# A change to a kernel

A Trainium2 kernel in raw Bass. Each change is traced through the code before it is run; then its result is given, and at the end why.

## The inputs

From the reference program:

~~~python
D_MODEL = 1024
BATCH = 1
SEQ = 512
DEPTH = 2
DEC_BATCH = 8
DEC_SEQ = 8
PAST_LEN = 4096
PAGE_SIZE = 128
N_MIXERS = 2
N_A_LAYERS = (DEPTH + 1) // 2
N_B_LAYERS = DEPTH // 2
HEAD_SIZE = 64
RWKV_HEADS = D_MODEL // HEAD_SIZE
DECAY_LORA = 64
AAA_LORA = 64
GATE_LORA = 128
GN_EPS = 6.4e-4
CONV_WIDTH = 31
LN_EPS = 1e-5
N_KEYS = 128
N_EXPERTS = N_KEYS * N_KEYS
PEER_HEADS = 8
PEER_TOPK = 16
PEER_DQ = 256
PEER_DK_HALF = PEER_DQ // 2
PEER_BLOCK = 128
RMS_EPS = 1e-6
kernel_name = "rwkv7_conformerconv_peer_hybrid_step"
_drawn_inputs = setup_inputs
def setup_inputs(seed: int = 0) -> dict:
    key = jax.random.key(seed)
    ks = iter(jax.random.split(key, 64))
    f32 = jnp.float32
    nrm = lambda shape, scale: jax.random.normal(next(ks), shape, f32) * scale
    D, A, Bn = D_MODEL, N_A_LAYERS, N_B_LAYERS
    H, N = RWKV_HEADS, HEAD_SIZE
    return {
        "x_prompt": nrm((BATCH, SEQ, D), 1.0),
        "x_sample": nrm((DEC_BATCH, DEC_SEQ, D), 1.0),
        "state_wkv": nrm((A, DEC_BATCH, H, N, N), 0.5),
        "state_shift": nrm((A, DEC_BATCH, D), 1.0),
        "state_conv": nrm((Bn, DEC_BATCH, CONV_WIDTH - 1, D), 0.5),
        "rwkv_mu": jax.random.uniform(next(ks), (A, 6, D), f32),
        "rwkv_w_rkv": nrm((A, 3, D, D), D ** -0.5),
        "rwkv_w0": nrm((A, D), 0.5) - 1.0,
        "rwkv_w1": nrm((A, D, DECAY_LORA), D ** -0.5),
        "rwkv_w2": nrm((A, DECAY_LORA, D), 0.5 * DECAY_LORA ** -0.5),
        "rwkv_a0": nrm((A, D), 0.1),
        "rwkv_a1": nrm((A, D, AAA_LORA), D ** -0.5),
        "rwkv_a2": nrm((A, AAA_LORA, D), 0.5 * AAA_LORA ** -0.5),
        "rwkv_g1": nrm((A, D, GATE_LORA), D ** -0.5),
        "rwkv_g2": nrm((A, GATE_LORA, D), GATE_LORA ** -0.5),
        "rwkv_k_k": 0.85 + nrm((A, D), 0.05),
        "rwkv_k_a": 1.0 + nrm((A, D), 0.05),
        "rwkv_r_k": nrm((A, H, N), 0.1),
        "rwkv_ln_w": 1.0 + nrm((A, D), 0.05),
        "rwkv_ln_b": nrm((A, D), 0.01),
        "rwkv_w_o": nrm((A, D, D), D ** -0.5),
        "conv_w_pw1": nrm((Bn, D, 2 * D), D ** -0.5),
        "conv_b_pw1": nrm((Bn, 2 * D), 0.01),
        "conv_w_dw": nrm((Bn, CONV_WIDTH, D), CONV_WIDTH ** -0.5),
        "conv_b_dw": nrm((Bn, D), 0.01),
        "conv_ln_g": 1.0 + nrm((Bn, D), 0.05),
        "conv_ln_b": nrm((Bn, D), 0.01),
        "conv_w_pw2": nrm((Bn, D, D), D ** -0.5),
        "conv_b_pw2": nrm((Bn, D), 0.01),
        "norm_mix": 1.0 + nrm((DEPTH, D), 0.05),
        "norm_ffn": 1.0 + nrm((DEPTH, D), 0.05),
        "peer_w_q": nrm((DEPTH, D, PEER_HEADS * PEER_DQ), D ** -0.5),
        "peer_sub_keys": nrm((DEPTH, PEER_HEADS, 2, N_KEYS, PEER_DK_HALF), PEER_DK_HALF ** -0.5),
        "peer_u": nrm((DEPTH, N_EXPERTS, D), D ** -0.5),
        "peer_v": nrm((DEPTH, N_EXPERTS, D), PEER_HEADS ** -0.5),
        "norm_final": 1.0 + nrm((D,), 0.05),
    }
def setup_inputs(seed=0):
    import zlib
    import numpy as np
    out = dict(_drawn_inputs(seed))
    spreads = {}
    factors = {'rwkv_ln_b': 2.774,
     'conv_b_pw1': 4.516,
     'conv_b_dw': 3.308,
     'conv_ln_b': 4.989,
     'conv_b_pw2': 3.636}
    for name, (base, spread) in spreads.items():
        noise = np.random.default_rng([zlib.crc32(name.encode()), seed]).standard_normal(out[name].shape)
        drawn = base * np.exp(spread * noise) if base else spread * noise
        out[name] = __import__('jax').numpy.asarray(drawn.astype(out[name].dtype))
    for name, factor in factors.items():
        out[name] = (out[name] * factor).astype(out[name].dtype)
    return out
~~~

## The kernel

This version passes the check below. Parts that the changes do not touch are left out, as marked.

~~~python
import concourse.bass as bass
from concourse import mybir
from contextlib import ExitStack
import numpy as np
F32 = mybir.dt.float32
U32 = mybir.dt.uint32
ALU = mybir.AluOpType
ACT = mybir.ActivationFunctionType
AX = mybir.AxisListType
P = 128
D = 1024
C = D // P
T = 512
SB, ST = 8, 8
NS = SB * ST
N = T + NS
HALF = N // 2
NB = T // P
HD = 64
TAPS = 31
PAST = TAPS - 1
HEADS, TOPK, NKEYS = 8, 16, 128
# ... lines 23 to 29 left out
 NMIX0, NMIX1, NFFN0, NFFN1, NFIN, TAP0) = (0, 6, 7, 8, 9, 10, 11, 12, 13, 14, 15, 16, 17, 18,
                                            19, 20, 21, 22, 23, 24)
NPAR = TAP0 + TAPS
class Steps:
    def __init__(self, sem, names, start=0, a_pass_ahead=False):
        self.sem, self.names, self.next = sem, list(names), 0
        self.start = len(self.names) if a_pass_ahead else start
    def value(self, name, i=0):
        return i * len(self.names) + (self.start + self.names.index(name) + 1)
    def all_before(self, i):
        return i * len(self.names) + self.start
    def before(self, name, i):
        assert self.start == len(self.names)
        return i * len(self.names) + (self.names.index(name) + 1)
    def begin(self, engine):
        assert self.start and self.next == 0
        engine.sem_inc(self.sem, self.start)
    def at(self, name):
        assert self.names[self.next] == name, (name, self.names[self.next])
        self.next = (self.next + 1) % len(self.names)
        return self.sem
class Region:
    def __init__(self, tensor, at=0):
        self.tensor, self.at = tensor, at
    def cut(self, *shape, parts=P, dtype=F32):
        n = int(np.prod(shape))
        view = self.tensor[0:parts, self.at:self.at + n]
        self.at += n
        assert self.at <= self.tensor.shape[1], (self.at, self.tensor.shape)
        if dtype != F32:
            view = view.bitcast(dtype)
        if len(shape) == 2:
            view = view.rearrange("p (a b) -> p a b", b=shape[1])
        if len(shape) == 3:
            view = view.rearrange("p (a b c) -> p a b c", b=shape[1], c=shape[2])
        return view
def halves(view):
    return view.rearrange("p (a b) -> p a b", b=HALF)
def of_banks(psum, bank, parts=slice(0, P)):
    return psum[parts, bank:bank + 2, 0:HALF]
def unsq(view, axis, n):
# ... lines 71 to 76 stand in the diff
    stored = K.sem(f"{n}_stored")
    sq = [K.small[:, 0:N], K.small[:, N:2 * N]]
    root, inv = K.small[:, 2 * N:3 * N], K.small[:, 3 * N:4 * N]
    with nc.Block() as block:
        @block.scalar
        def _(act):
# ... lines 83 to 94 stand in the diff
                    last = pe.matmul(K.ps[:, h, 0:HALF], K.ones, sq[c % 2][:, h * HALF:(h + 1) * HALF],
                                     start=c == 0, stop=c == C - 1)
# ... lines 97 to 102 stand in the diff
            for c in range(C):
                dve.scalar_tensor_tensor(out=out[:, c, :], in0=K.x[:, c, :],
                                                    scalar=K.par[:, gain, c:c + 1], in1=inv,
                                                    op0=ALU.mult, op1=ALU.mult).then_inc(dve_s.at(f"scaled{c}"), 1)
        @block.sync
        def _(sp):
            for buffer, source, loaded in ahead:
                sp.dma_start(buffer, source).then_inc(loaded, 16)
            if store is not None:
                for c in range(C):
                    sp.wait_ge(dve_s.sem, dve_s.value(f"scaled{c}"))
# ... lines 114 to 137 stand in the diff
    with nc.Block() as block:
        @block.sync
        def _(sp):
            sp.wait_ge(rows_ready, 1)
            sp.dma_start(I["o_shift"], new_shift).then_inc(stored, 16)
            sp.wait_ge(stored, 16)
        @block.vector
        def _(dve):
            dve.wait_ge(loaded, 32)
            hs, xs = (v[:, :, T:N].rearrange("p c (b t) -> p c b t", t=ST) for v in (h, xx))
            dve.tensor_tensor(xx[:, :, 1:T], h[:, :, 0:T - 1], h[:, :, 1:T], ALU.subtract)
            dve.tensor_scalar(xx[:, :, 0:1], h[:, :, 0:1], -1.0, None, ALU.mult)
            dve.tensor_tensor(xs[:, :, :, 0], shift, hs[:, :, :, 0], ALU.subtract)
            for c in range(C):
# ... lines 152 to 180 stand in the diff
            act.activation(new_shift[:, :, 0:1], h[:, :, T - 1:T], ACT.Copy)
            act.activation(new_shift[:, :, 1:], h[:, :, T:N].rearrange("p c (b t) -> p c b t", t=ST)[:, :, :, ST - 1],
# ... lines 183 to 194 stand in the diff
    dead_at = R.at
# ... lines 196 to 203 stand in the diff
    L, L_low = R.cut(2, NB, HD), R.cut(2, NB, HD)
    XY = [R.cut(2, 2 * P)]
    R.cut(3, P)
    x_end = R.at
    XT, XTd = R.cut(2, NB, P), R.cut(2, NB, HD)
    g_at = R.at
    G, RB, RK = (R.cut(2, NB, P) for _ in range(3))
    g_s = [f(), f()]
    bon = [None, f()]
    state, s_state = R.cut(P), R.cut(SB, P)
# ... lines 214 to 227 left out
    sc_state, s_tmp = [Q3.cut(P) for _ in range(2)], Q3.cut(P)
    r_tok, u_tok = Q3.cut(P), Q3.cut(P)
    bon[0], y_s = Q3.cut(N), Q3.cut(N)
    assert Q3.at <= X_EARLY * N
# ... lines 232 to 239 stand in the diff
        for i in range(C):
            for x in steps:
                n = i + x.startswith("+") - x.startswith("-")
# ... lines 243 to 256 stand in the diff
                  + "+k0 R0 +w0 +a0 s_tok +w1 +a1 U0 s_y1 R1 U1 +k1 s_y2 R2 U2 +exps +r0 +n1 +n0".split()
                  + "R3 U3 +r1 s_U +v0 Y +v1 ysq sd".split()))
    dve_s = Steps(K.sem("wkv_dve"), passes("logs kf kk rk factors",
                  ["bonus"] + [f"{x}{e}" for x in ("maskLT", "level0_") for e in range(2)]
# ... lines 261 to 264 left out
    pool_s = Steps(K.sem("wkv_pool"), passes("", ["s_copies"]
                   + [f"co{l}_{e}" for l in range(1, LEVELS - 1) for e in range(2)] + ["XT_sides"]))
    assert NB == 4 and SLEVELS == 3
    ps = K.ps
# ... lines 269 to 271 left out
    of_half = lambda h: slice(h * HALF, (h + 1) * HALF)
# ... lines 273 to 282 left out
    with nc.Block() as block:
        @block.sync
        def _(sp):
            weight = (1, 0, 2)
            def load_state(i):
                for e in range(2):
                    q = of_head(e)
                    sp.dma_start(s_state[q, :, q], I["state"][i, q]).then_inc(state_loaded, 16)
            def store_s_state(i):
                sp.wait_ge(dve_s.sem, dve_s.value(f"s_state.{i}"))
# ... lines 293 to 308 stand in the diff
                    sp.dma_start(prm, I["cpar"][i + 1]).then_inc(prm_loaded, 16)
                    sp.wait_ge(pe_s.sem, pe_s.value(f"g.{i}"))
                    sp.dma_start(low2, I["low2"][i + 1]).then_inc(low_loaded, 16)
                else:
                    for j, name in enumerate(("k1", "r1")):
                        sp.wait_ge(pe_s.sem, pe_s.value(f"{name}.{i}"))
                        sp.dma_start(K.w[j], I["w_o"][j]).then_inc(wo_loaded[j], 16)
# ... lines 316 to 319 left out
                sp.wait_ge(dve_s.sem, dve_s.value(f"state{NB - 1}.{i}"))
                for e in range(2):
                    q = of_head(e)
                    sp.dma_start(I["o_wkv_p"][i, q], state[q, q]).then_inc(p_stored, 16)
            sp.wait_ge(dve_s.sem, dve_s.value(f"y.{C - 1}"))
            sp.dma_start(K.x[:, X_EARLY:C, :], I["x"][:, X_EARLY:C, :]).then_inc(x_back, 16)
            store_s_state(C - 1)
            sp.dma_start(K.x[:, 0:X_EARLY, :], I["x"][:, 0:X_EARLY, :]).then_inc(x_back, 16)
# ... lines 328 to 330 left out
        def _(pe):
            def project(n, src, j, h, name):
                for k in range(C):
                    last = pe.matmul(ps[:, 2 + h, 0:HALF], K.w[j][:, k, :], src[:, k, of_half(h)], start=k == 0, stop=k == C - 1)
                    if k == C - 1:
                        last.then_inc(pe_s.at(f"{name}{h}.{n}"), 1)
# ... lines 337 to 353 stand in the diff
                pe.wait_ge(wl[1], n * 16 + 16)
                yield from project(n, xm[0], 1, 0, "r")
                pe.wait_ge(act_s.sem, act_s.value(f"k1.{n}"))
                norm_sums(n, 1)
                yield
                pe.wait_ge(act_s.sem, act_s.value(f"r0.{n}"))
                norm_sums(n, 0)
                yield
                pe.wait_ge(act_s.sem, act_s.value(f"n1.{n}"))
                yield from project(n, xm[0], 1, 1, "r")
                pe.wait_ge(wl[2], n * 16 + 16)
                pe.wait_ge(act_s.sem, act_s.value(f"n0.{n}"))
                yield from project(n, xm[2], 2, 0, "v")
                pe.wait_ge(act_s.sem, act_s.value(f"r1.{n}"))
                yield from project(n, xm[2], 2, 1, "v")
            def small_gram(i, name, left, right, bank, tiles):
                for b in range(NB):
                    for j, left_half, right_half, at_col in tiles:
                        for e in range(2):
                            col = slice(at_col + b * HD, at_col + (b + 1) * HD)
                            last = pe.matmul(ps[of_head(j), bank[e], col], left[of_head(e), block_half(b, left_half)],
                                             right[of_head(e), block_half(b, right_half)], start=True, stop=True)
                            if b == NB - 1 and j == 1 and at_col == tiles[-1][3]:
                                last.then_inc(pe_s.at(f"gram_{name}{e}.{i}"), 1)
            def tokens(i, name, src, bank):
# ... lines 379 to 386 stand in the diff
                    for _ in range(count):
                        next(ahead, None)
                if i:
                    pe.wait_ge(dve_s.sem, dve_s.value(f"s_y.{i - 1}"))
                for h in range(2):
                    last = pe.matmul(ps[:, 4 + h, 0:HALF], low2[:, 1, :], hid_g[:, of_half(h)], start=True, stop=True)
                last.then_inc(pe_s.at(f"g.{i}"), 1)
                pe.wait_ge(act_s.sem, act_s.value(f"v1.{i}"))
# ... lines 395 to 402 left out
                bank = {("G", 0): 0, ("G", 1): 1, ("RB", 0): 2, ("RB", 1): 6, ("RK", 0): 3, ("RK", 1): 7}
# ... lines 404 to 461 left out
                def rows_R(b):
                    t = slice(b * P, (b + 1) * P)
                    if b:
                        pe.wait_ge(dve_s.sem, dve_s.value(f"state{b - 1}.{i}"))
# ... lines 466 to 478 left out
                def rows_Y_S(b):
# ... lines 480 to 486 left out
                    last.then_inc(pe_s.at(f"Y{b}.{i}"), 1)
# ... lines 488 to 541 left out
                pe.wait_ge(state_loaded, i * 32 + 32)
# ... lines 543 to 571 left out
                pe.wait_ge(act_s.sem, act_s.value(f"Y.{i}"))
# ... lines 573 to 583 left out
                for h in range(2):
                    last = pe.matmul(ps[:, h, 0:HALF], K.headones, ysq[:, of_half(h)], start=True, stop=True)
                last.then_inc(pe_s.at(f"var.{i}"), 1)
        @block.scalar
        def _(act):
            def decay_and_rate(n, h):
                act.wait_ge(pe_s.sem, pe_s.value(f"wa{h}.{n}"))
# ... lines 591 to 608 stand in the diff
                    act.activation(e_pos, cum, ACT.Exp, scale=-KAPPA)
                if part == 1:
                    act.activation(e_neg, cum, ACT.Exp, scale=KAPPA)
                if part == 2:
# ... lines 613 to 628 stand in the diff
                n, more = i + 1, i < C - 1
                act.wait_ge(pe_s.sem, pe_s.value(f"g.{i}"))
                act.activation(halves(g_s[i % 2]), of_banks(ps, 4), ACT.Copy).then_inc(act_s.at(f"g.{i}"), 1)
                for e, bank in enumerate((6, 7)):
                    act.wait_ge(pe_s.sem, pe_s.value(f"gram_L{e}.{i}"))
                    act.activation(L[:, e], by_block(ps[:, bank, 0:NB * HD]), ACT.Copy)
                    act.activation(L_low[HD:P, e], by_block(ps[HD:P, bank, NB * HD:2 * NB * HD]), ACT.Copy).then_inc(act_s.at(f"gram_L{e}.{i}"), 1)
                for l in range(1, LEVELS):
                    for g in range(2):
                        act.wait_ge(pe_s.sem, pe_s.value(f"y{l}_{g}.{i}"))
                        f = slice(0, P + HD if l < LEVELS - 1 else 2 * P)
                        act.activation(XY[g][:, :, f], ps[:, 4 * g:4 * g + 2, f], ACT.Copy).then_inc(act_s.at(f"y{l}_{g}.{i}"), 1)
                    if l <= 3:
                        j, bank, name = ((2, 6, "tok_v"), (0, 7, "tok_b"), (1, 6, "tok_k"))[l - 1]
                        act.wait_ge(pe_s.sem, pe_s.value(f"{name}.{i}"))
                        act.activation(ptok[:, j], by_block(ps[:, bank, :]), ACT.Copy).then_inc(act_s.at(f"{name}.{i}"), 1)
                def rows_R(b):
                    act.wait_ge(pe_s.sem, pe_s.value(f"R{b}.{i}"))
                    act.activation(r_tok, ps[:, 0, 0:P], ACT.Copy).then_inc(act_s.at(f"R{b}.{i}"), 1)
                def rows_U(b):
                    act.wait_ge(pe_s.sem, pe_s.value(f"U{b}.{i}"))
                    act.activation(u_tok, ps[:, 0, P:2 * P], ACT.Copy).then_inc(act_s.at(f"U{b}.{i}"), 1)
# ... lines 651 to 656 left out
                if more:
                    act.wait_ge(prm_loaded, n * 16 + 16)
# ... lines 659 to 663 left out
                act.activation(stok, ps[:, 4, 0:2 * P].rearrange("p (j f) -> p j f", f=P), ACT.Copy).then_inc(act_s.at(f"s_tok.{i}"), 1)
# ... lines 665 to 688 left out
                act.activation(su_tok, ps[0:NS, 7, 0:P], ACT.Copy).then_inc(act_s.at(f"s_U.{i}"), 1)
                if more:
                    value(n, 0)
                act.wait_ge(pe_s.sem, pe_s.value(f"Y{NB - 1}.{i}"))
                act.activation(y_s[:, 0:T], ps[:, 1, :], ACT.Copy).then_inc(act_s.at(f"Y.{i}"), 1)
# ... lines 694 to 696 left out
                act.activation(ysq, yc, ACT.Square).then_inc(act_s.at(f"ysq.{i}"), 1)
                act.wait_ge(pe_s.sem, pe_s.value(f"var.{i}"))
                act.activation(halves(sd), of_banks(ps, 0), ACT.Sqrt, bias=K.eps[:, 1:2], scale=1.0 / HD).then_inc(act_s.at(f"sd.{i}"), 1)
# ... lines 700 to 705 stand in the diff
                dve.wait_ge(prm_loaded, n * 16 + 16)
                dve.tensor_copy(ln[:, n % 2], prm[:, LN_W:LN_W + 2])
                dve.wait_ge(act_s.sem, act_s.value(f"w1.{n}"))
                dve.tensor_tensor_scan(cum, K.reset, sg, 0.0, ALU.mult, ALU.add)
                dve.drain()
                blocks = cum[:, 0:T].rearrange("p (b t) -> p b t", t=P)
                seqs = cum[:, T:N].rearrange("p (b t) -> p b t", t=ST)
                dve.tensor_copy(sc[:, 0:NB], blocks[:, :, P // 2 - 1])
                dve.tensor_copy(sc[:, NB:2 * NB], blocks[:, :, P - 1])
                dve.tensor_copy(sc[:, 3 * NB:3 * NB + SB], seqs[:, :, ST - 1])
                dve.drain()
                tt(sc[:, 2 * NB:3 * NB], sc[:, NB:2 * NB], sc[:, 0:NB], ALU.subtract)
                tt(blocks, blocks, unsq(sc[:, 0:NB], 2, P), ALU.subtract)
# ... lines 719 to 725 stand in the diff
            def reciprocal(view, part):
                at = slice(part * N // 4, (part + 1) * N // 4)
                dve.reciprocal(view[:, at], view[:, at])
            def norm_floor(n):
                dve.wait_ge(act_s.sem, act_s.value(f"n0.{n}"))
                ts(nrm, nrm, 1e-12, None, ALU.max)
                dve.drain()
            def unit_key(n):
                dve.drain()
                stt(out=kk, in0=k_s, scalar=prm[:, K_K:K_K + 1], in1=nrm, op0=ALU.mult, op1=ALU.mult).then_inc(dve_s.at(f"kk.{n}"), 1)
            def bonus_terms(n):
                dve.wait_ge(act_s.sem, act_s.value(f"r1.{n}"))
                stt(out=rk, in0=r_s, scalar=prm[:, R_K:R_K + 1], in1=kf, op0=ALU.mult, op1=ALU.mult).then_inc(dve_s.at(f"rk.{n}"), 1)
            def make_factors(n):
                dve.wait_ge(act_s.sem, act_s.value(f"exps.{n}"))
# ... lines 741 to 781 left out
            for i in range(C):
                n, more = i + 1, i < C - 1
                behind = last_norm(i - 1) if i else iter(())
                dve.wait_ge(act_s.sem, act_s.value(f"v1.{i}"))
                dve.wait_ge(pe_s.sem, pe_s.value(f"bonus.{i}"))
                tt(halves(bon[i % 2]), of_banks(ps, 2), halves(v_s), ALU.mult).then_inc(dve_s.at(f"bonus.{i}"), 1)
                for e in range(2):
                    dve.wait_ge(pe_s.sem, pe_s.value(f"gram_LT{e}.{i}"))
                    tt(XTd[:, e], by_block(ps[:, 4 + e, 0:NB * HD]), unsq(lev(0, 1), 1, NB), ALU.mult).then_inc(dve_s.at(f"maskLT{e}.{i}"), 1)
                dve.drain()
                for e in range(2):
                    tt(XTd[:, e], XTd[:, e], unsq(K.ident2, 1, NB), ALU.add).then_inc(dve_s.at(f"level0_{e}.{i}"), 1)
                banks = {("G", 0): 0, ("G", 1): 1, ("RB", 0): 2, ("RB", 1): 6, ("RK", 0): 3, ("RK", 1): 7}
                for name, dst, mask in (("G", G, K.m_before), ("RB", RB, K.m_upto), ("RK", RK, K.m_upto)):
                    for e in range(2):
                        dve.wait_ge(pe_s.sem, pe_s.value(f"gram_{name}{e}.{i}"))
                        tt(dst[:, e], by_block(ps[:, banks[name, e], :]), unsq(mask, 1, NB), ALU.mult).then_inc(dve_s.at(f"gram{name}{e}.{i}"), 1)
# ... lines 799 to 801 left out
                for l in range(1, LEVELS):
                    for g in range(2):
                        dve.wait_ge(pe_s.sem, pe_s.value(f"dXT{l}_{g}.{i}"))
                        if l < LEVELS - 1:
                            rows = later(XTd[:, :, 2 * g:2 * g + 2].rearrange("p e b f -> p e (b f)"), l)
                            tt(rows, rows, packed(ps[:, 4 * g:4 * g + 2, D_AT:D_AT + HD], l), ALU.add).then_inc(dve_s.at(f"XT{l}_{g}.{i}"), 1)
# ... lines 808 to 813 left out
                def update_state(b):
# ... lines 815 to 823 left out
                    last.then_inc(dve_s.at(f"state{b}.{i}"), 1)
# ... lines 825 to 848 left out
                tt(sXT, sXT, ps[0:NS, 4, 0:2 * NS].rearrange("p (e f) -> p e f", f=NS), ALU.add).then_inc(dve_s.at(f"s_X2.{i}"), 1)
# ... lines 850 to 857 left out
                tt(sr_tok, s_rows[0:NS, :], ps[0:NS, 4, 0:P], ALU.add).then_inc(dve_s.at(f"s_RT.{i}"), 1)
# ... lines 859 to 869 left out
                dve.tensor_copy(y_s[:, T:N], ps[:, 4, 0:NS]).then_inc(dve_s.at(f"s_y.{i}"), 1)
# ... lines 871 to 874 left out
                stt(out=halves(yc), in0=of_banks(ps, 0), scalar=-1.0 / HD, in1=halves(y_s),
                    op0=ALU.mult, op1=ALU.add).then_inc(dve_s.at(f"yc.{i}"), 1)
# ... lines 877 to 879 left out
                for h in range(2):
                    hb = slice(4 * h, 4 * h + 4)
                    last = tt(s_prod[:, hb, :], ps[:, 6 + h, :].rearrange("p (b f) -> p b f", f=P), unsq(K.headones, 1, 4), ALU.mult)
                last.then_inc(dve_s.at(f"s_prod.{i}"), 1)
            dve.drain()
            for _ in last_norm(C - 1):
# ... lines 886 to 891 stand in the diff
                pool.wait_ge(act_s.sem, act_s.value(f"v1.{i}"))
                pool.tensor_copy(s_vv, unsq(v_s[:, T:N], 1, 2)).then_inc(pool_s.at(f"s_copies.{i}"), 1)
                for l in range(1, LEVELS - 1):
                    for g in range(2):
# ... lines 896 to 911 left out
def retrieval_and_conv(nc, K, I, wo_loaded, x_back):
# ... lines 913 to 926 left out
    R = Region(K.arena)
# ... lines 928 to 944 left out
    part = R.cut(2, TOPK)
    idx = R.cut(4, TOPK, dtype=U32)
    neg_max, gate, share, gate_sum, gate_inv = R.cut(4), R.cut(4, TOPK), R.cut(4, TOPK), R.cut(4), R.cut(4)
# ... lines 948 to 961 left out
    wl = [K.sem(f"w_q{j}") for j in range(2)]
# ... lines 963 to 965 left out
    ask_pe, ask_act = Steps(K.sem("ask_pe"), asked), Steps(K.sem("ask_act"), asked)
# ... lines 967 to 998 left out
    pe_b, act_b, dve_b = Steps(K.sem("bg_pe"), pe_names), Steps(K.sem("bg_act"), act_names), Steps(K.sem("bg_dve"), dve_names)
    last_out = ("n0A", "n0B", "n1A", "n1B")
    ps = K.ps
    BANK = (5, 6)
# ... lines 1003 to 1023 left out
    with nc.Block() as block:
        @block.sync
        def _(sp):
            tick = Tick()
            def load_query(q):
# ... lines 1029 to 1031 left out
                for j in range(2):
                    if q == 0:
                        sp.wait_ge(pe_b.sem, pe_b.value(f"wA.product{C - 2 + j}"))
                    sp.dma_start(K.w9[j], I["w_q"][p // 2, 2 * head + j]).then_inc(wl[j], 16)
            def conv_loads(n, half, t):
                past, loads = half * 2 * C, [0, 0]
                for c in range(C):
# ... lines 1039 to 1043 left out
                    for j in range(2):
                        sp.dma_start(wb[j], I["w_pw1"][2 * c + j]).then_inc(bl[j], 16)
                    if half:
# ... lines 1047 to 1049 left out
                        sp.dma_start(uss[c % 2][:, :, 0:PAST], I["state_conv"][c]).then_inc(small[c % 2], 16)
# ... lines 1051 to 1056 left out
                for c in range(C):
# ... lines 1058 to 1060 left out
                    sp.dma_start(wb[c % 2], I["w_pw2"][c]).then_inc(bl[c % 2], 16)
            def output_loads(t):
                for c in range(C):
# ... lines 1064 to 1066 left out
                    sp.dma_start(wb[c % 2], I["w_o"][c]).then_inc(bl[c % 2], 16)
            def store(n, c):
                sp.wait_ge(dve_b.sem, dve_b.value(f"{n}.glu{c}"))
                sp.dma_start(I["o_conv_p"][c], ups[c % 2][:, 2 * P:2 * P + PAST]).then_inc(stored, 16)
                sp.dma_start(I["o_conv_s"][c], uss[c % 2][:, :, ST:ST + PAST]).then_inc(stored, 16)
            def store_y(n, half, at):
                yield from tick.until(at)
                for c in range(C):
                    sp.wait_ge(dve_b.sem, dve_b.value(f"{n}.out{c}"))
                    sp.dma_start(I["o_y"][:, c, cols(half)], h[half][:, c, :]).then_inc(out_stored, 16)
# ... lines 1077 to 1084 left out
            for c in range(2, C):
                sp.wait_ge(pe_b.sem, pe_b.value(f"wA.product{c - 2}"))
                sp.dma_start(K.w[c % 2], I["w_o"][c]).then_inc(wo_loaded[c % 2], 16)
# ... lines 1088 to 1116 left out
        def _(pe):
            tick = Tick()
            def query(q, j, piece):
                p, head = PASSES[q]
                half = p % 2
                if piece == 0:
                    pe.wait_ge(wl[j], 16 * q + 16)
# ... lines 1124 to 1174 left out
            def to_tokens(n, half, at, norm_name):
                yield from tick.until(at)
                pe.wait_ge(dve_b.sem, dve_b.value(f"{norm_name}.out{C - 1}"))
                for i, u in enumerate(UNITS[half]):
                    for e in range(2):
# ... lines 1180 to 1185 left out
                        for c in range(4):
                            src = h[half][:, 4 * e + c, of_unit(u)[1]] if u < NB else twice[:, 4 * e + c, :]
# ... lines 1188 to 1201 left out
            def linear(n, half, at, src, weights, loaded, before):
                for c in range(C):
# ... lines 1204 to 1206 left out
                    pe.wait_ge(loaded[c % 2], 16 * (before + c // 2) + 16)
# ... lines 1208 to 1212 left out
            def conv(n, half, t):
                w = WIDTH[half]
                gate = ps[:, 5, w:2 * w] if half == 0 else ps[:, 6, 0:w]
                total = ps[:, 6 if half == 0 else 4, 0:w]
                part = ps[:, 5 + half, 0:2 * P]
# ... lines 1218 to 1312 left out
        def _(act):
# ... lines 1314 to 1369 left out
            def norm(n, half, at, x_ready):
# ... lines 1371 to 1376 left out
                act.activation(root[:, 0:WIDTH[half]], ps[:, 5, 0:WIDTH[half]], ACT.Sqrt, bias=K.eps[:, 0:1],
                               scale=1.0 / D).then_inc(act_b.at(f"{n}.root"), 1)
# ... lines 1379 to 1391 left out
            def conv(n, half, t):
                w = WIDTH[half]
                gate_in = ps[:, 5, w:2 * w] if half == 0 else ps[:, 6, 0:w]
                part = ps[:, 5 + half, 0:2 * P]
# ... lines 1396 to 1412 left out
                for c in range(C):
                    yield from tick.until(t["ln"] + 4 + c // 2)
                    act.wait_ge(dve_b.sem, dve_b.value(f"{n}.centred{c}"))
                    act.activation(h[half][:, c, :], cv[half][:, c, :], ACT.Square).then_inc(act_b.at(f"{n}.square{c}"), 1)
                yield from tick.until(t["ln"] + 10)
                act.wait_ge(pe_b.sem, pe_b.value(f"{n}.varied{C - 1}"))
                act.activation(root[:, 0:w], ps[:, 5, 0:w], ACT.Sqrt, bias=K.eps[:, 2:3], scale=1.0 / D).then_inc(act_b.at(f"{n}.root"), 1)
                for c in range(C):
                    yield from tick.until(t["ln"] + 14 + c // 2)
                    act.wait_ge(dve_b.sem, dve_b.value(f"{n}.scaled{c}"))
                    act.activation(cv[half][:, c, :], cv[half][:, c, :], ACT.Silu, bias=K.par[:, CLN_B, c:c + 1],
                                   scale=K.par[:, CLN_G, c:c + 1]).then_inc(act_b.at(f"{n}.silu{c}"), 1)
# ... lines 1425 to 1479 left out
        def _(dve):
# ... lines 1481 to 1530 left out
            def weigh(s):
# ... lines 1532 to 1535 left out
                if SEQ[s][2] < NB:
                    ts(share[:, b, :], gate[:, b, :], gate_inv[:, b:b + 1], None, ALU.mult).then_inc(shared, 1)
# ... lines 1538 to 1563 left out
            def linear(n, half, at, bias=None):
                for c in range(C):
                    yield from tick.until(at + 3 * c + 4)
                    dve.wait_ge(pe_b.sem, pe_b.value(f"{n}.product{c}"))
                    if n == "wA" and c == 0:
                        dve.wait_ge(x_back, 32)
                    dst = K.x[:, c, cols(half)]
                    add = 0.0 if bias is None else K.par[:, bias, c:c + 1]
                    stt(out=dst, in0=ps[:, BANK[c % 2], 0:WIDTH[half]], scalar=add, in1=dst,
                        op0=ALU.add, op1=ALU.add).then_inc(dve_b.at(f"{n}.into_x{c}"), 1)
            def flush(n, half, at):
                for i, u in enumerate(UNITS[half]):
                    for e in range(2 if u < NB else 1):
# ... lines 1577 to 1579 left out
                        got = ps[:, BANK[r % 2], :].rearrange("p (c t) -> p c t", t=P)
                        to = u * P + e * HD
                        for k in range(2):
                            dst = K.x[:, 4 * k:4 * k + 4, to:to + HD]
                            last = tt(dst, dst, got[:, :, k * HD:(k + 1) * HD], ALU.add)
                        last.then_inc(dve_b.at(f"{n}.added{r}"), 1)
            def conv(n, half, t):
# ... lines 1587 to 1603 left out
                def sample_taps(c, us, e):
                    weight = unsq(K.par[:, TAP0:TAP0 + TAPS, c], 1, SB)
# ... lines 1606 to 1707 left out
        self.par = sb("par", [P, NPAR, C])
        self.cst = sb("cst", [P, CST_COLS])
        self.level = sb("level", [P, 2 * LEVELS, P])
# ... lines 1711 to 1713 left out
        self.arena = sb("arena", [P, ARENA])
        self.ps = ctx.enter_context(nc.psum_tensor("psum", [P, 8, 512], F32))[:, :, :]
        cut = Region(self.cst)
# ... lines 1717 to 1723 left out
    def sem(self, name):
        return self.ctx.enter_context(self.nc.semaphore(name))
# ... lines 1726 to 1729 left out
CST_COLS = 5 * P + 2 * NS + SB + TOPK + N + NS
def build(nc, I):
    with ExitStack() as ctx:
        K = Kernel(nc, ctx)
        base = C * N
        h = Region(K.arena, 0).cut(C, N)
        work = base
        K.small = K.arena[:, ARENA - 4 * N:ARENA]
        load_constants(nc, K, I)
# ... lines 1739 to 1754 stand in the diff
    levels = []
    for l in range(LEVELS):
        m = ((t >> (l + 1)) == (s >> (l + 1))) & ((t >> l) % 2 == 1) & ((s >> l) % 2 == 0)
        for v in (m, m.T):
            levels += [np.tile(v[0:HD, 0:HD], (2, 2))]
    tn, sn = np.arange(NS)[:, None], np.arange(NS)[None, :]
    same = (tn // ST) == (sn // ST)
    reset = np.ones(N)
    reset[0:T:P] = 0
# ... lines 1764 to 1769 left out
    cst = np.concatenate([np.asarray(p, np.float32) for p in parts], axis=1)
    return cst, np.stack([np.asarray(m, np.float32) for m in levels], axis=1)
def kernel(**inputs):
# ... lines 1773 to 1785 left out
    par = np.stack(rows).reshape(NPAR, C, P)
    cst, level = constants()
    r, k, v = (chunks(a["rwkv_w_rkv"][0, j]) for j in range(3))
    low1 = np.concatenate([a["rwkv_w1"][0], a["rwkv_a1"][0], a["rwkv_g1"][0]], axis=1)
    low2 = np.concatenate([a["rwkv_w2"][0], a["rwkv_a2"][0], a["rwkv_g2"][0]], axis=0)
# ... lines 1791 to 1816 left out
    I = {k: nc.dram_tensor(f"in_{k}", v.shape, F32, kind="ExternalInput").ap() for k, v in arrays.items()}
    I |= {k: nc.dram_tensor(f"out_{k}", s, F32, kind="ExternalOutput").ap() for k, s in outs.items()}
    I["uv"] = I["uv0"], I["uv1"]
    build(nc, I)
    got = run_bass_kernel_spmd(nc, [{f"in_{k}": con(v) for k, v in arrays.items()}], core_ids=[0]).results[0]
    y, shift, wp, ws, cp, cs = (np.asarray(got[f"out_{k}"]) for k in outs)
# ... lines 1823 to 1831 left out
~~~

## The check

Each version is built for the chip and then run in the instruction-level simulator with its race detector on. The run must end, and the outputs must be finite and agree with the reference within bounds. A version can fail by a data race, a semaphore race, a deadlock, NaN or inf, wrong values, a read of memory that it has not written, or a refusal by the build. The simulator fills memory that was never written with NaN and refuses most reads of bytes that still belong to an earlier tile.

## Change 1, to the kernel above

~~~diff
--- before.py
+++ after.py
@@ -71,6 +71,7 @@
     return view.unsqueeze(axis).to_broadcast(list(view.shape[:axis]) + [n] + list(view.shape[axis:]))
 def rmsnorm(nc, K, gain, out, store=None, ahead=()):
     n = K.name()
+    x_in, constants = K.x_in, K.constants
     act_s = Steps(K.sem(f"{n}_act"), [f"square{c}" for c in range(C)] + ["root"])
     pe_s = Steps(K.sem(f"{n}_pe"), [f"summed{c}" for c in range(C)])
     dve_s = Steps(K.sem(f"{n}_dve"), [f"scaled{c}" for c in range(C)])
@@ -83,12 +84,15 @@
             for c in range(C):
                 if c >= 2:
                     act.wait_ge(pe_s.sem, pe_s.value(f"summed{c - 2}"))
+                if c % 2 == 0:
+                    act.wait_ge(x_in[c // 2], 16)
                 act.activation(sq[c % 2], K.x[:, c, :], ACT.Square).then_inc(act_s.at(f"square{c}"), 1)
             act.wait_ge(pe_s.sem, pe_s.value(f"summed{C - 1}"))
             act.activation(halves(root), of_banks(K.ps, 0), ACT.Sqrt,
                                       bias=K.eps[:, 0:1], scale=1.0 / D).then_inc(act_s.at("root"), 1)
         @block.tensor
         def _(pe):
+            pe.wait_ge(constants, 32)
             for c in range(C):
                 pe.wait_ge(act_s.sem, act_s.value(f"square{c}"))
                 for h in range(2):
@@ -97,6 +101,7 @@
                 last.then_inc(pe_s.at(f"summed{c}"), 1)
         @block.vector
         def _(dve):
+            dve.wait_ge(constants, 32)
             dve.wait_ge(act_s.sem, act_s.value("root"))
             dve.reciprocal(inv, root)
             dve.drain()
@@ -114,24 +119,26 @@
                     sp.dma_start(store[:, c, :], out[:, c, :]).then_inc(stored, 16)
                 sp.wait_ge(stored, 16 * C)
 def load_constants(nc, K, I):
-    loaded = K.sem("constants_loaded")
+    K.x_in, K.constants, K.level_in = [K.sem(f"x_in{j}") for j in range(C // 2)], K.sem("constants_loaded"), K.sem("level_in")
     with nc.Block() as block:
         @block.sync
         def _(sp):
-            pairs = [(K.x, I["x"]), (K.par, I["par"]), (K.cst, I["cst"]), (K.level, I["level"])]
-            for dst, src in pairs:
-                sp.dma_start(dst, src).then_inc(loaded, 16)
-            sp.wait_ge(loaded, 16 * len(pairs))
+            for dst, src in ((K.cst, I["cst"]), (K.par, I["par"])):
+                sp.dma_start(dst, src).then_inc(K.constants, 16)
+            for j in range(C // 2):
+                sp.dma_start(K.x[:, 2 * j:2 * j + 2, :], I["x"][:, 2 * j:2 * j + 2, :]).then_inc(K.x_in[j], 16)
         @block.gpsimd
         def _(pool):
             for j, eps in enumerate((RMS_EPS, GN_EPS, LN_EPS)):
                 pool.memset(K.eps[:, j:j + 1], eps)
-def time_mix_inputs(nc, K, I, h, xx, xm, hid_wa, hid_g, loaded):
+def time_mix_inputs(nc, K, I, h, xx, xm, hid_wa, hid_g, loaded, wl):
     n = "mix"
     low, shift = K.low, K.shift
     stored, rows_ready = K.sem(f"{n}_stored"), K.sem(f"{n}_rows_ready")
     new_shift = K.new_shift
-    mixes = [f"mixed{m}_{k}" for m in (3, 4, 5) for k in range(C)]
+    ROUNDS = ((3, 1, 4), (4, 0, 6), (5, 2, 0))
+    mixes = [f"{x}_{k}" for m, j, _ in ROUNDS for k in range(C) for x in (f"mixed{m}", f"xm{j}")]
+    act_s = Steps(K.sem(f"{n}_act"), ["decay", "rate", "gate"])
     dve_s = Steps(K.sem(f"{n}_dve"), mixes)
     pe_s = Steps(K.sem(f"{n}_pe"), [f"used{m}_{k}" for m in (3, 4, 5) for k in range(C)])
     tmp = [K.small[:, 0:N], K.small[:, N:2 * N]]
@@ -152,29 +159,33 @@
                 dve.tensor_tensor(xs[:, c, :, 1:ST], hs[:, c, :, 0:ST - 1], hs[:, c, :, 1:ST], ALU.subtract)
             dve.drain()
             q = 0
-            for m in (3, 4, 5):
+            for m, j, _ in ROUNDS:
                 for k in range(C):
                     if q >= 2:
                         dve.wait_ge(pe_s.sem, q - 1)
-                    dve.scalar_tensor_tensor(out=tmp[q % 2], in0=xx[:, k, :],
-                                                        scalar=K.par[:, MU0 + m, k:k + 1], in1=h[:, k, :],
-                                                        op0=ALU.mult, op1=ALU.add).then_inc(dve_s.at(f"mixed{m}_{k}"), 1)
-                    dve.scalar_tensor_tensor(out=xm[m - 3][:, k, :], in0=xx[:, k, :],
-                                             scalar=K.par[:, MU0 + m - 3, k:k + 1], in1=h[:, k, :],
-                                             op0=ALU.mult, op1=ALU.add)
+                    for mu, out, name in ((m, tmp[q % 2], f"mixed{m}"), (j, xm[j][:, k, :], f"xm{j}")):
+                        dve.scalar_tensor_tensor(out=out, in0=xx[:, k, :], scalar=K.par[:, MU0 + mu, k:k + 1], in1=h[:, k, :],
+                                                 op0=ALU.mult, op1=ALU.add).then_inc(dve_s.at(f"{name}_{k}"), 1)
                     q += 1
         @block.tensor
         def _(pe):
             pe.wait_ge(loaded, 32)
             q = 0
-            for m, part, lo, hi in ((3, slice(0, 64), 0, 64), (4, slice(64, P), 64, 128), (5, slice(0, P), 128, 256)):
+            for (m, j, bank), part, lo, hi, at, w in zip(ROUNDS, (slice(0, 64), slice(64, P), slice(0, P)), (0, 64, 128),
+                                                         (64, 128, 256), (0, 0, 2), (0, 1, 2)):
+                pe.wait_ge(wl[w], 16)
+                if m == 5:
+                    pe.wait_ge(act_s.sem, act_s.value("rate"))
                 for k in range(C):
                     pe.wait_ge(dve_s.sem, dve_s.value(f"mixed{m}_{k}"))
                     for s in range(2):
-                        last = pe.matmul(K.ps[part, 2 * (m - 3) + s, 0:HALF], low[:, k, lo:hi],
-                                         tmp[q % 2][:, s * HALF:(s + 1) * HALF],
+                        last = pe.matmul(K.ps[part, at + s, 0:HALF], low[:, k, lo:hi], tmp[q % 2][:, s * HALF:(s + 1) * HALF],
                                          start=k == 0, stop=k == C - 1)
                     last.then_inc(pe_s.at(f"used{m}_{k}"), 1)
+                    pe.wait_ge(dve_s.sem, dve_s.value(f"xm{j}_{k}"))
+                    for s in range(2):
+                        pe.matmul(K.ps[:, bank + s, 0:HALF], K.w[w][:, k, :], xm[j][:, k, s * HALF:(s + 1) * HALF],
+                                  start=k == 0, stop=k == C - 1)
                     q += 1
         @block.scalar
         def _(act):
@@ -183,12 +194,12 @@
                            ACT.Copy)
             act.drain().then_inc(rows_ready, 1)
             act.wait_ge(pe_s.sem, pe_s.value(f"used3_{C - 1}"))
-            act.activation(halves(hid_wa[0:64, :]), of_banks(K.ps, 0, slice(0, 64)), ACT.Tanh)
+            act.activation(halves(hid_wa[0:64, :]), of_banks(K.ps, 0, slice(0, 64)), ACT.Tanh).then_inc(act_s.at("decay"), 1)
             act.wait_ge(pe_s.sem, pe_s.value(f"used4_{C - 1}"))
-            act.activation(halves(hid_wa[64:P, :]), of_banks(K.ps, 2, slice(64, P)), ACT.Copy)
+            act.activation(halves(hid_wa[64:P, :]), of_banks(K.ps, 0, slice(64, P)), ACT.Copy).then_inc(act_s.at("rate"), 1)
             act.wait_ge(pe_s.sem, pe_s.value(f"used5_{C - 1}"))
-            act.activation(halves(hid_g), of_banks(K.ps, 4), ACT.Sigmoid)
-def wkv(nc, K, I, xm, y_out, hid_wa, hid_g, R, wo_loaded, x_back):
+            act.activation(halves(hid_g), of_banks(K.ps, 2), ACT.Sigmoid).then_inc(act_s.at("gate"), 1)
+def wkv(nc, K, I, xm, y_out, hid_wa, hid_g, R, wo_loaded, x_back, low2, prm, low_loaded, prm_loaded, wl):
     f = lambda: R.cut(N)
     r_s, k_s, sg, sq, kk, cum, lprev, kf = f(), f(), f(), f(), f(), f(), f(), f()
     av, v_s, nrm = f(), f(), f()
@@ -196,8 +207,7 @@
     e_pos, e_neg, e_prev, factors = f(), f(), f(), R.cut(4, N)
     at, rt, bt, kt = (factors[:, j, :] for j in range(4))
     ba, rk = lprev, sq
-    low2 = R.cut(2, P)
-    prm, ln = R.cut(NPAR), R.cut(2, 2)
+    ln = R.cut(2, 2)
     sc, esc = R.cut(3 * NB + SB), R.cut(2, 3 * NB + SB)
     ptok = R.cut(3, NB, P)
     l_at = R.at
@@ -232,8 +242,7 @@
     Q3 = Region(Q3.tensor, X_EARLY * N)
     yc, ysq = Q3.cut(N), Q3.cut(N)
     sd, s_prod = ysq, s_pick
-    wl = [K.sem(f"wkv_w{j}") for j in range(3)]
-    low_loaded, prm_loaded, state_loaded = (K.sem(f"wkv_{x}_loaded") for x in ("low", "prm", "state"))
+    state_loaded = K.sem("wkv_state_loaded")
     p_stored, s_stored, zeroed = (K.sem(f"wkv_{x}") for x in ("p_stored", "s_stored", "zeroed"))
     def passes(front, steps):
         names = [f"{x}.0" for x in front.split()]
@@ -243,14 +252,14 @@
                 if 0 <= n < C:
                     names.append(f"{x.lstrip('+-')}.{n}")
         return names + [f"{x[1:]}.{C - 1}" for x in steps if x.startswith("-")]
-    pe_s = Steps(K.sem("wkv_pe"), passes("k0 wa0 wa1 k1 r0 n1 n0 r1 v0 v1",
+    pe_s = Steps(K.sem("wkv_pe"), passes("wa0 wa1 n1 n0",
                  ["g", "bonus"] + [f"gram_{x}{e}" for x in ("L", "LT", "G", "RB", "RK") for e in range(2)]
                  + [x for l in range(1, LEVELS) for x in (f"y{l}_0", f"y{l}_1",
                                                          {1: "tok_v", 2: "tok_b", 3: "tok_k", LEVELS - 1: "+k0"}.get(l),
                                                          f"dXT{l}_0", f"dXT{l}_1") if x]
                  + "R0 +wa0 s_tok s_gram0 s_gram1 +wa1 U0 Y0 S0 s_y1 R1 +k1 s_d1 U1 Y1 S1 s_y2 R2 +r0 s_d2 U2 +n1".split()
                  + "Y2 S2 s_RT +n0 R3 U3 s_U +r1 Y3 S3 s_Y +v0 mean +v1 s_S var".split()))
-    act_s = Steps(K.sem("wkv_act"), passes("k0 w0 a0 w1 a1 k1 exps r0 n1 n0 r1 v0 v1",
+    act_s = Steps(K.sem("wkv_act"), passes("k0 k1 w0 a0 w1 a1 r0 r1 n1 n0 exps v0 v1",
                   ["g", "gram_L0", "gram_L1"]
                   + [x for l in range(1, LEVELS) for x in (f"y{l}_0", f"y{l}_1",
                                                           {1: "tok_v", 2: "tok_b", 3: "tok_k"}.get(l)) if x]
@@ -293,16 +302,13 @@
                 for e in range(2):
                     q = of_head(e)
                     sp.dma_start(I["o_wkv_s"][i, q], s_state[q, :, q]).then_inc(s_stored, 16)
-            sp.dma_start(low2, I["low2"][0]).then_inc(low_loaded, 16)
-            sp.dma_start(prm, I["cpar"][0]).then_inc(prm_loaded, 16)
-            for j, m in enumerate(weight):
-                sp.dma_start(K.w[j], I["w_rkv"][m]).then_inc(wl[j], 16)
             sp.wait_ge(zeroed, 1)
             load_state(0)
             for i in range(C):
                 if i < C - 1:
                     for j, name in enumerate(("k1", "r1", "v1")):
-                        sp.wait_ge(pe_s.sem, pe_s.value(f"{name}.{i}"))
+                        if i:
+                            sp.wait_ge(pe_s.sem, pe_s.value(f"{name}.{i}"))
                         sp.dma_start(K.w[j], I["w_rkv"][3 * (i + 1) + weight[j]]).then_inc(wl[j], 16)
                     sp.wait_ge(act_s.sem, act_s.value(f"k1.{i}"))
                     sp.wait_ge(dve_s.sem, dve_s.value(f"rk.{i}"))
@@ -337,17 +343,26 @@
                     yield
             def norm_sums(n, h):
                 pe.matmul(ps[:, 2 + h, 0:HALF], K.headones, sq[:, of_half(h)], start=True, stop=True).then_inc(pe_s.at(f"n{h}.{n}"), 1)
+            def decay_and_rate(n, h):
+                pe.matmul(ps[:, 2, 0:HALF], low2[0:HD, 0, :], hid_wa[0:HD, of_half(h)], start=True, stop=True)
+                pe.matmul(ps[:, 3, 0:HALF], low2[HD:P, 0, :], hid_wa[HD:P, of_half(h)], start=True,
+                          stop=True).then_inc(pe_s.at(f"wa{h}.{n}"), 1)
+            def first_front():
+                pe.wait_ge(low_loaded, 16)
+                decay_and_rate(0, 0)
+                pe.wait_ge(act_s.sem, act_s.value("a0.0"))
+                decay_and_rate(0, 1)
+                pe.wait_ge(act_s.sem, act_s.value("a1.0"))
+                norm_sums(0, 1)
+                norm_sums(0, 0)
             def front(n):
                 pe.wait_ge(wl[0], n * 16 + 16)
-                if n:
-                    pe.wait_ge(dve_s.sem, dve_s.value(f"gramRK0.{n - 1}"))
+                pe.wait_ge(dve_s.sem, dve_s.value(f"gramRK0.{n - 1}"))
                 yield from project(n, xm[1], 0, 0, "k")
                 pe.wait_ge(low_loaded, n * 16 + 16)
                 for h in range(2):
                     pe.wait_ge(act_s.sem, act_s.value(f"{('k0', 'a0')[h]}.{n}"))
-                    pe.matmul(ps[:, 2, 0:HALF], low2[0:HD, 0, :], hid_wa[0:HD, of_half(h)], start=True, stop=True)
-                    pe.matmul(ps[:, 3, 0:HALF], low2[HD:P, 0, :], hid_wa[HD:P, of_half(h)], start=True,
-                              stop=True).then_inc(pe_s.at(f"wa{h}.{n}"), 1)
+                    decay_and_rate(n, h)
                     yield
                 pe.wait_ge(act_s.sem, act_s.value(f"a1.{n}"))
                 yield from project(n, xm[1], 0, 1, "k")
@@ -379,8 +394,7 @@
                 for b in range(NB):
                     last = pe.transpose(ps[:, bank, b * P:(b + 1) * P], src[:, b * P:(b + 1) * P], K.ident)
                 last.then_inc(pe_s.at(f"{name}.{i}"), 1)
-            for _ in front(0):
-                pass
+            first_front()
             for i in range(C):
                 ahead = front(i + 1) if i < C - 1 else iter(())
                 def fill(count):
@@ -591,18 +605,22 @@
                 act.activation(sg[:, of_half(h)], ps[:, 2, 0:HALF], ACT.Sigmoid, bias=prm[:, W0:W0 + 1]).then_inc(act_s.at(f"w{h}.{n}"), 1)
                 act.activation(av[:, of_half(h)], ps[:, 3, 0:HALF], ACT.Sigmoid, bias=prm[:, A0:A0 + 1]).then_inc(act_s.at(f"a{h}.{n}"), 1)
             def key(n, h):
-                act.wait_ge(pe_s.sem, pe_s.value(f"k{h}.{n}"))
-                act.activation(k_s[:, of_half(h)], ps[:, 2 + h, 0:HALF], ACT.Copy)
-                act.activation(sq[:, of_half(h)], ps[:, 2 + h, 0:HALF], ACT.Square, scale=prm[:, K_K:K_K + 1]).then_inc(act_s.at(f"k{h}.{n}"), 1)
+                if n:
+                    act.wait_ge(pe_s.sem, pe_s.value(f"k{h}.{n}"))
+                got = ps[:, (2 if n else 4) + h, 0:HALF]
+                act.activation(k_s[:, of_half(h)], got, ACT.Copy)
+                act.activation(sq[:, of_half(h)], got, ACT.Square, scale=prm[:, K_K:K_K + 1]).then_inc(act_s.at(f"k{h}.{n}"), 1)
             def receptance(n, h):
-                act.wait_ge(pe_s.sem, pe_s.value(f"r{h}.{n}"))
-                act.activation(r_s[:, of_half(h)], ps[:, 2 + h, 0:HALF], ACT.Copy).then_inc(act_s.at(f"r{h}.{n}"), 1)
+                if n:
+                    act.wait_ge(pe_s.sem, pe_s.value(f"r{h}.{n}"))
+                act.activation(r_s[:, of_half(h)], ps[:, (2 if n else 6) + h, 0:HALF], ACT.Copy).then_inc(act_s.at(f"r{h}.{n}"), 1)
             def key_norm(n, h):
                 act.wait_ge(pe_s.sem, pe_s.value(f"n{h}.{n}"))
                 act.activation(nrm[:, of_half(h)], ps[:, 2 + h, 0:HALF], ACT.Sqrt).then_inc(act_s.at(f"n{h}.{n}"), 1)
             def value(n, h):
-                act.wait_ge(pe_s.sem, pe_s.value(f"v{h}.{n}"))
-                act.activation(v_s[:, of_half(h)], ps[:, 2 + h, 0:HALF], ACT.Copy).then_inc(act_s.at(f"v{h}.{n}"), 1)
+                if n:
+                    act.wait_ge(pe_s.sem, pe_s.value(f"v{h}.{n}"))
+                act.activation(v_s[:, of_half(h)], ps[:, (2 if n else 0) + h, 0:HALF], ACT.Copy).then_inc(act_s.at(f"v{h}.{n}"), 1)
             def exps(n, part):
                 if part == 0:
                     act.wait_ge(dve_s.sem, dve_s.value(f"logs.{n}"))
@@ -613,16 +631,16 @@
                     act.activation(e_prev, lprev, ACT.Exp, scale=-KAPPA)
                     act.activation(esc[:, n % 2], sc, ACT.Exp, scale=-KAPPA).then_inc(act_s.at(f"exps.{n}"), 1)
             act.wait_ge(prm_loaded, 16)
-            key(0, 0)
+            for h in range(2):
+                key(0, h)
             for h in range(2):
                 decay_and_rate(0, h)
-            key(0, 1)
+            for h in range(2):
+                receptance(0, h)
+            key_norm(0, 1)
+            key_norm(0, 0)
             for part in range(3):
                 exps(0, part)
-            receptance(0, 0)
-            key_norm(0, 1)
-            key_norm(0, 0)
-            receptance(0, 1)
             for h in range(2):
                 value(0, h)
             for i in range(C):
@@ -700,6 +718,7 @@
         @block.vector
         def _(dve):
             tt, ts, stt = dve.tensor_tensor, dve.tensor_scalar, dve.scalar_tensor_tensor
+            dve.wait_ge(K.level_in, 16)
             dve.memset(s_state, 0.0).then_inc(zeroed, 1)
             dve.memset(XT, 0.0)
             def logs(n):
@@ -719,7 +738,7 @@
                 dve.drain()
                 tt(lprev, cum, sg, ALU.subtract).then_inc(dve_s.at(f"logs.{n}"), 1)
             def rated_key(n):
-                dve.wait_ge(act_s.sem, act_s.value(f"k1.{n}"))
+                dve.wait_ge(act_s.sem, act_s.value(f"{'k1' if n else 'a1'}.{n}"))
                 ts(kf, av, 1.0, prm[:, K_A:K_A + 1], ALU.subtract, ALU.mult)
                 dve.drain()
                 stt(out=kf, in0=kf, scalar=1.0, in1=k_s, op0=ALU.add, op1=ALU.mult).then_inc(dve_s.at(f"kf.{n}"), 1)
@@ -886,6 +905,7 @@
                 pass
         @block.gpsimd
         def _(pool):
+            pool.wait_ge(K.level_in, 16)
             for i in range(C):
                 pool.wait_ge(dve_s.sem, dve_s.value(f"factors.{i}"))
                 pool.tensor_copy(s_factors, factors[:, :, T:N])
@@ -1739,16 +1759,20 @@
         pair = lambda name: [K.sem(f"{name}_loaded{j}") for j in range(2)]
         wo_loaded, x_back = pair("w_o"), K.sem("x_back")
         R = Region(K.arena, work)
+        low2, prm = R.cut(2, P), R.cut(NPAR)
+        low2_loaded, prm_loaded, wl = K.sem("wkv_low_loaded"), K.sem("wkv_prm_loaded"), [K.sem(f"wkv_w{j}") for j in range(3)]
+        first = [(low2, I["low2"][0], low2_loaded), (prm, I["cpar"][0], prm_loaded)]
+        first += [(K.w[j], I["w_rkv"][m], wl[j]) for j, m in enumerate((1, 0, 2))] + [(K.level, I["level"], K.level_in)]
         xm = [R.cut(C, N) for _ in range(3)]
         hid_wa, hid_g = R.cut(N), R.cut(N)
         X = Region(K.arena, R.at)
         xx = X.cut(C, N)
         K.low, K.shift, K.new_shift = X.cut(C, 2 * P), X.cut(C, SB), X.cut(C, 1 + SB)
         low_loaded = K.sem("low1_loaded")
-        rmsnorm(nc, K, NMIX0, h, ahead=[(K.low, I["low1"], low_loaded), (K.shift, I["shift"], low_loaded)])
-        time_mix_inputs(nc, K, I, h, xx, xm, hid_wa, hid_g, low_loaded)
+        rmsnorm(nc, K, NMIX0, h, ahead=[(K.low, I["low1"], low_loaded), (K.shift, I["shift"], low_loaded)] + first)
+        time_mix_inputs(nc, K, I, h, xx, xm, hid_wa, hid_g, low_loaded, wl)
         Y = Region(K.arena, 0)
-        wkv(nc, K, I, xm, [Y.cut(C, T // 2), Y.cut(C, N - T // 2)], hid_wa, hid_g, R, wo_loaded, x_back)
+        wkv(nc, K, I, xm, [Y.cut(C, T // 2), Y.cut(C, N - T // 2)], hid_wa, hid_g, R, wo_loaded, x_back, low2, prm, low2_loaded, prm_loaded, wl)
         retrieval_and_conv(nc, K, I, wo_loaded, x_back)
 def constants():
     t, s = np.arange(P)[:, None], np.arange(P)[None, :]
~~~

### Trace

1. Hunks in order.
 - `rmsnorm`: ACT waits `x_in[c // 2]`; PE and DVE wait `constants` 32.
 - `load_constants`: `cst` and `par` share `constants`; `K.x` loads as four pairs of chunks; the closing wait is gone.
 - `time_mix_inputs`: `ROUNDS`, `act_s`, increments for `xm`, first k/r/v projections into banks 4-5, 6-7 and 0-1; rate moves to banks 0-1, gate to 2-3.
 - `wkv`: `low2`, `prm`, `wl` come from outside; `first_front` on PE; new front orders; ACT takes pass 0 from banks 4-7 and 0-1; first weight reloads lose their PE wait; DVE and Pool wait `level_in`.
 - `build`: `low2` and `prm` are cut before `xm`; their loads and `K.level` join `ahead`.

2. Do the unfinished loads meet every first read? ACT reads chunks 0 and 1 after `x_in[0]` reaches 16, and chunks 6 and 7 after `x_in[3]`. Each semaphore has one DMA, so 16 is its full count. `K.ones` and `K.par` wait for 32, which both constant DMAs must complete to give. DVE reads `K.x` after `root`, which follows `summed7`, every square and all four x waits. `K.eps` is a Pool write before the block boundary that the old code also relied on. These reads are covered.

3. Do the early loads land on live memory? In floats, `h` is 0 to 4608, `low2` 4608 to 4864, and `prm` is 55 wide to 4919. `xm` ends at 18743, `hid_g` at 19895, `xx` at 24503, `K.low` at 26551, and the shift buffers at 26687. `X` starts after `hid_g`, so `xx` cannot cover `low2` or `prm`. `K.small` is the arena's last 2304 floats. The wkv cuts need over 5 KiB times several beyond 19895 (eighteen N-wide rows alone reach 30263, `ptok` 31799, then more), so `K.small` stays above 26687. Moving the two cuts leaves the total and everything from `ln` onward unchanged. No overlap.

4. Mixing ring. For q=0 DVE writes `tmp[0]` (value 1), then `xm[1][:,0]` (value 2); PE waits for 1 and for 2 by name. At q=2 DVE waits pe 1, the finished read of `tmp[0]`; at q=12 it waits 11, and at q=23 it waits 22. `used` is attached to the second low matmul, so both halves are read. `xm` is written once per chunk. The mu indices stay 3/1, 4/0 and 5/2. The sequence asserted by `dve_s.at` matches. Closed.

5. Are weights and sources paired? `first` loads matrices 1, 0, 2 to `K.w[0..2]`: k, r, v. The zip gives w=0 with `xm[1]`, w=1 with `xm[0]`, w=2 with `xm[2]`, the pairs that `front` uses. Each waits `wl[w]` at 16, its only DMA so far.

6. PSUM in time mixing. Decay uses banks 0-1 at partitions 0-63, k uses 4-5. Next, rate uses banks 0-1 at 64-127, r uses 6-7. Can rate's `start` clear decay, or collide with the Tanh read? The Trainium skill's PSUM page makes both the zero region and the collision per bank and 32-partition quadrant, and these quadrants differ. Value writes all of banks 0-1 only after `rate`; ACT orders the decay read before it. Gate in 2-3 is a separate bank from value. Each group spans 288 fp32 columns, 1152 bytes, with start at k=0 and stop at k=7. ACT waits only for `used3_7` and `used4_7`, both before PE's wait on `rate`, so no cycle exists.

7. The last value matmuls have no increment. Who orders their completion before wkv's ACT reads banks 0-1? They end the block, as the old final `xm` writes and gate activation did without increments; the printed program relies on block exit finishing engine work. The same exit covers reloading `K.w[j]` for i=0 without a PE wait. PE saw each `wl` at 16 before that exit, and `front(1)` waits 32. Increments cannot mix.

8. wkv pass 0 on PE and ACT. ACT copies k from banks 4 and 5, then waits `wa0`. PE writes banks 2-3, signals wa0, waits a0, rewrites them, signals wa1, waits a1, then writes bank 3 for n1 and bank 2 for n0. Norm sums read both `sq` halves, written before a1. ACT takes r from 6-7, then n1, n0, exps, v0, v1. PE's names `wa0 wa1 n1 n0` and ACT's `k0 k1 w0 a0 w1 a1 r0 r1 n1 n0 exps v0 v1` agree with the calls.

9. Are stored projections overwritten early? `g.0` writes 4-5; PE has passed a1.0, which follows k1.0. The next printed wait is `v1.0`, after ACT has read r from 6-7 and v from 0-1. The printed bonus and gram banks come after that. Closed.

10. `rk` aliases `sq`, and r1.0 now precedes n1.0. Can DVE overwrite `sq` while PE sums it? DVE's order is logs, kf, kk, rk; kk needs `nrm`, and `norm_floor` waits n0.0, which follows PE's n0. The placement of the first calls is left out, but the asserted names put kk before rk. That protects `sq`.

11. `kf` now waits a1.0. exps waits `logs.0`; of ACT's steps, logs needs only w1.0. The kk path needs n0.0, which does not need exps. No cycle.

12. `prm` is reloaded after act k1.0 and dve rk.0. k1.0 now precedes the bias reads of w and a. However, rk.0 waits r1.0, which follows those activations, and DVE's own `prm` reads precede rk. The reload of `low2` waits g.0, after both wa matmuls. Those early signals are sufficient together.

13. Removed PE names such as k1.0 would fail a lookup; SP's wait has `if i`, and ACT's have `if n`. For i=1, `front(1)` supplies them. The else branch at i=7 finds them. Printed lines contain no stale lookup.

14. `K.level` is read by DVE through `lev`, after `level_in` 16; Pool waits too. Masks `m_before` and `m_upto` are presumed in `cst`, already waited; the omitted definitions do not show otherwise. `zeroed` follows a load already queued, so state loading cannot lock it.

15. No fault is established. The riskiest new access is PE's rate write beside ACT's decay read in banks 0-1; disjoint quadrants close it, and `act_s.value("rate")` closes the later full-width reuse. The early `sq` alias is closed by `norm_floor`'s n0 wait. The forecast is a pass, with the remaining doubt in omitted readers and in how finely bank conflicts are checked.

Verdict before the run: it passes the check (chance of passing: 83 in 100).

### Result

The version passed the check. It also gave the right result on a Trainium2 chip.

## Why change 1 passed

A near version failed with a data race:

~~~text
RaceCondition: Single-core race (core 0)
READ(arena) without proper synchronization with prior op WRITE(arena) which is Activation instruction #22, but this READ is only synchronized with Activation instructions through #21.
Prior Instruction I-5121 : ACT Activation out=[dt.float32@arena_set+24791:[[41450, 128], [1, 288]]] in=[dt.float32@psum_set+1536:[[4096, 128], [1, 288]], dt.float32@arena_set+4871:[[41450, 128], [1, 1]], 1, 0] func=ActivationFunctionType.Sigmoid  update:S[wkv_act]++1
[cut]
~~~

From that version to this one:

~~~diff
--- before.py
+++ after.py
@@ -739,5 +739,5 @@
                 tt(lprev, cum, sg, ALU.subtract).then_inc(dve_s.at(f"logs.{n}"), 1)
             def rated_key(n):
-                dve.wait_ge(act_s.sem, act_s.value(f"k1.{n}"))
+                dve.wait_ge(act_s.sem, act_s.value(f"{'k1' if n else 'a1'}.{n}"))
                 ts(kf, av, 1.0, prm[:, K_A:K_A + 1], ALU.subtract, ALU.mult)
                 dve.drain()
~~~

The easiest break is the first pass of `rated_key`. The change reorders ACT's front from `k0 w0 a0 w1 a1 k1` to `k0 k1 w0 a0 w1 a1`, so `k1.0` no longer implies that `av` is written. The helper reads `av` and `k_s`. Its new wait, `{'k1' if n else 'a1'}`, names `a1.0`, which comes after both keys. Later passes keep the order in which `k1` follows `a1`.

The near version waited for `k1` in pass 0 too. Its message names a Sigmoid from PSUM offset 1536, which is bank 3, into arena column 24791. Counting the cuts puts `av` at 24503, so 24791 is its second half: the `a1.0` write. DVE was synchronized only through ACT #21, which fits the `w1.0` wait in `logs`; `a1.0` is the next ACT instruction, #22. The printed part of the message does not name the reader; the `ts(kf, av, ...)` line, which follows the changed wait and reads `av`, fits. In the passing kernel before the change, `k1.0` stood after `a1.0` on ACT, and that protected the same wait.

The deciding rule comes from the code and message: a wait covers the producer's increments only up to its value, so where no other wait, chain through another engine or barrier orders the read, that value must reach the last needed write or a later compute or drain increment of that engine.

The trace in hindsight. Step 11 decided it: "`kf` now waits a1.0", with `av` complete and both `k_s` halves earlier on ACT. The near run confirms that need. Step 15 ranks the bank 0-1 sharing as riskiest and leaves this wait out of its summary.

Step 3 is false at "`ptok` 31799": `ln` (4), `sc` (20) and `esc` (40) come before it, so it ends at 31863. The message's row length of 41450 puts `K.small` at 39146, still above 26687. Step 4 says the mu indices "stay 3/1, 4/0 and 5/2"; the old loop paired 3 with 0 and 4 with 1, and what stays is that each `xm[j]` is mixed with mu `j`. Step 6 says "ACT waits only for used3_7 and used4_7"; ACT also waits for `used5_7`, but after the `rate` increment.

Steps 10 and 14 lean on left-out calls and mask definitions, step 7 on block exit finishing engine work. The simulator and chip passes reveal no fault there, but prove no general rule.

To carry over. When a change reorders one engine's increments, check each consumer's wait against every operand it reads, because a wait that used to cover a second buffer by order may stop before that buffer's last write.
